# A change to a kernel

A Trainium2 kernel in raw Bass. Each change is traced through the code before it is run; then its result is given, and at the end why.

## The inputs

From the reference program:

~~~python
D_MODEL = 1024
BATCH = 1
SEQ = 256
DEPTH = 2
CTX_LEN = 256
GRID_W = 64
EPS = 1e-6
MLA_HEADS = 4
MLA_Q_RANK = 256
MLA_KV_RANK = 128
MLA_NOPE = 64
MLA_ROPE = 32
MLA_V = 64
ROPE_BASE = 10000.0
Q_BLOCK = 128
NA_HEADS = 4
NA_DIM = 64
NA_KR = 8
NA_KC = 16
ML_HEADS = 4
ML_QK = 64
ML_V = 128
ML_CHUNK = 128
N_EXPERTS = 16
D_EXPERT = 1024
EC_FACTOR = 2
MLA_W = MLA_HEADS * MLA_V
NA_W = NA_HEADS * NA_DIM
ML_W = ML_HEADS * ML_V
IN_SIZES = (MLA_Q_RANK, MLA_KV_RANK, MLA_ROPE,
            NA_W, NA_W, NA_W,
            ML_HEADS * ML_QK, ML_HEADS * ML_QK, ML_W, ML_W, 4 * ML_HEADS,
            3 * D_MODEL)
D_IN = sum(IN_SIZES)
kernel_name = 'hybrid_mla_natten_mlstm_ecmoe_diffusion'
_drawn_inputs = setup_inputs
def setup_inputs(seed: int = 0) -> dict:
    key = jax.random.key(seed)
    ks = iter(jax.random.split(key, 32))
    nrm = lambda shape, scale: jax.random.normal(next(ks), shape, jnp.float32) * scale
    L, D = DEPTH, D_MODEL
    f_bias = jnp.linspace(3.0, 6.0, ML_HEADS)
    gate_base = jnp.concatenate([jnp.zeros(ML_HEADS), f_bias, jnp.zeros(ML_HEADS), f_bias])
    return {
        'x': nrm((BATCH, SEQ, D), 1.0),
        'c': nrm((BATCH, D), 1.0),
        'ctx': nrm((BATCH, CTX_LEN, D), 1.0),
        'c_ctx': nrm((D,), 1.0),
        'w_mod': nrm((L, D, 6 * D), 0.5 * D ** -0.5),
        'b_mod': nrm((L, 6 * D), 0.02),
        'g_pre1': 1.0 + nrm((L, D), 0.02),
        'g_post1': 1.0 + nrm((L, D), 0.02),
        'g_pre2': 1.0 + nrm((L, D), 0.02),
        'g_post2': 1.0 + nrm((L, D), 0.02),
        'w_in': nrm((L, D, D_IN), D ** -0.5),
        'g_q': 1.0 + nrm((L, MLA_Q_RANK), 0.02),
        'g_kv': 1.0 + nrm((L, MLA_KV_RANK), 0.02),
        'w_uq': nrm((L, MLA_Q_RANK, MLA_HEADS, MLA_NOPE + MLA_ROPE), MLA_Q_RANK ** -0.5),
        'w_ukv': nrm((L, MLA_KV_RANK, MLA_HEADS, MLA_NOPE + MLA_V), MLA_KV_RANK ** -0.5),
        'rpb': nrm((L, NA_HEADS, 2 * NA_KR - 1, 2 * NA_KC - 1), 0.1),
        'b_ml_gates': gate_base + nrm((L, 4 * ML_HEADS), 0.1),
        'g_ml': 1.0 + nrm((L, ML_W), 0.02),
        'w_br_mla': nrm((L, MLA_W, D), MLA_W ** -0.5),
        'w_br_na': nrm((L, NA_W, D), NA_W ** -0.5),
        'w_br_ml': nrm((L, ML_W, D), ML_W ** -0.5),
        'w_out': nrm((L, D, D), D ** -0.5),
        'w_router': nrm((L, D, N_EXPERTS), D ** -0.5),
        'w_e1': nrm((L, N_EXPERTS, D, D_EXPERT), D ** -0.5),
        'w_e3': nrm((L, N_EXPERTS, D, D_EXPERT), D ** -0.5),
        'w_e2': nrm((L, N_EXPERTS, D_EXPERT, D), D_EXPERT ** -0.5),
    }
def setup_inputs(seed=0):
    import zlib
    import numpy as np
    out = dict(_drawn_inputs(seed))
    spreads = {}
    factors = {'g_post2': 3.091, 'g_q': 7.716, 'g_kv': 2.715, 'rpb': 5.281}
    for name, (base, spread) in spreads.items():
        noise = np.random.default_rng([zlib.crc32(name.encode()), seed]).standard_normal(out[name].shape)
        drawn = base * np.exp(spread * noise) if base else spread * noise
        out[name] = jnp.asarray(drawn.astype(out[name].dtype))
    for name, factor in factors.items():
        out[name] = (out[name] * factor).astype(out[name].dtype)
    return out
~~~

## The kernel

This version passes the check below. Parts that the changes do not touch are left out, as marked.

~~~python
from contextlib import ExitStack
import numpy as np
import concourse.bass as bass
from concourse import mybir
F32 = mybir.dt.float32
ALU = mybir.AluOpType
ACT = mybir.ActivationFunctionType
AX = mybir.AxisListType
P = 128
D = 1024
KD = D // P
CTX = 256
# ... lines 13 to 25 left out
N_EXP = 16
CAP = 32
GROUP = P // CAP
# ... lines 29 to 43 left out
class Layer:
    def __init__(self, n):
        self.n = n
        self.streams = [0, 1] if n == 0 else [1]
        self.chunks = [2 * s + c for s in self.streams for c in range(2)]
        self.t0 = self.chunks[0] * P
        self.tq = slice(self.t0, T)
        self.nt = len(self.chunks)
        self.ns = len(self.streams)
        self.units = [(kind, 2 * hp + i, t) for kind in ("mla", "na") for hp in range(HEADS // 2) for t in self.chunks
                      for i in range(2)]
        self.pairs = [(h, d) for h in range(HEADS) for d in range(2)]
        self.M = CAP * self.ns
        self.NT = P // self.M
        self.NW = D // self.NT
UNITS0, PAIRS0 = 32, 8
LAYER0 = dict(
    params_mg=16, params=64, wgp_ready=1, wuqr_ready=1, v_ones=1, rel_loaded=16 * 2 * HEADS, rel_ready=1,
    n1_rstd=4, n1_xn=4, n1_tr=KD, n1_lat=KD, n1_ctx=KD, n2_rstd=4, router_scaled=1, shift_ready=1, xt_lo=4, xt_hi=4, xt_act=4, xt_dve=4,
    abs_f=1, log1p=1, rows_ready=1, rows_tr=1, cols_ready=1, sc_ready=HEADS, e1_ready=4 * PAIRS0,
    exp_done=4 * PAIRS0, p_ready=PAIRS0, num_ready=2 * PAIRS0, num_used=2 * PAIRS0, head_rstd=1, hn_ready=1,
    hm_tr=HEADS, mlstm_out=HEADS, hm_taken=HEADS, lowrank_ready=1, roped=1,
    attn_score=UNITS0, attn_max=UNITS0, attn_exp=UNITS0, attn_p=UNITS0, attn_tr=UNITS0, attn_pt=UNITS0,
# ... lines 67 to 73 stand in the diff
def before(name, l):
    return LAYER0[name] * l
SUMMED = [{2: 6, 3: 15}, {}]
FIRST_GROUP = (1, 5)
FIRST_SUMMED = [[(0, 1), (), (2,), (3, 4, 5), (6, 7), (), ()], [(), (0, 1, 2), (3, 4), (5,), (6, 7), (), ()]]
def mods_summed(l, u):
    return [(o, u - first) for o, first in SUMMED[l].items() if first <= u < first + KD]
HALVES = (range(4), range(4, 8))
FIRST_DONE = ("first_", "")
def weight_loads(layer):
    loads = [("modcols", q, k) for q in range(2) for k in range(KD)] if layer == 0 else []
    for c, ks in zip((C_MQ, C_MK, C_MV, C_MV + BLK, C_NQ, C_NK, C_NV), FIRST_SUMMED[layer]):
        if c in (C_NQ, C_NV):
            loads.append(("max", layer, int(c == C_NV)))
        if layer or c not in (C_MQ, C_MK):
            loads.append(("in", layer, c, BLK))
        loads += [("mod", *MOD_GROUPS[FIRST_GROUP[layer]], k) for k in ks]
    loads += [("in", layer, C_CKV, C_NQ - C_CKV)]
    loads += [("in", layer, c, BLK) for c in (C_CQ, C_MO, C_MO + BLK)]
    loads += [("in", layer, C_BG + m * D, BLK) for m in range(3)]
    loads += [("branch", layer, jp) for jp in range(2)]
# ... lines 95 to 112 left out
PROJECTION_BANK, BANK_USED_BY = [], []
def _assign_banks():
    turn = 0
    for i, name in enumerate(FIRST_PROJECTIONS + (ORDERS[0] + ORDERS[1])[len(FIRST_PROJECTIONS):]):
        if i < len(FIRST_PROJECTIONS):
            b = (4, 7, 0, 1, 2, 3)[i]
        elif i >= len(PROJECTIONS) and name in ("mk0", "mk1"):
            b = 4 + 2 * int(name[2])
        elif i == len(PROJECTIONS):
            b = 5
        elif name[:2] in ("nq", "nk", "nv"):
            b = 7
        else:
            b = turn % 4
            turn += 1
        same = [i for i, c in enumerate(PROJECTION_BANK) if c == b]
        BANK_USED_BY.append(same[-1] if same else None)
        PROJECTION_BANK.append(b)
_assign_banks()
def pj_index(l, name):
    if l == 0 and name in FIRST_PROJECTIONS:
# ... lines 134 to 139 stand in the diff
        EXPERT_LOADS += [(_e, m, q) for m in range(2) for q in range(4)]
    if _e:
        EXPERT_LOADS += [(_e - 1, 2, q) for q in range(4)]
BASE = []
_n = 0
for _l in range(2):
    BASE.append(_n)
    _n += len(ring_loads(_l)) + len(EXPERT_LOADS)
SPARE = [{14: "yg", 17: "xst1", 20: "ya0", 23: "ya1", 56: "mix0", 72: "mix1", 88: "mix2", 104: "mix3", 120: "held", 136: "mixer_consts",
          40: "old_rows", 152: "params"},
         {2: "ctx_rows", 5: "mixer_consts", 8: "old_rows", 11: "ya0", 14: "mix0", 17: "yg", 20: "mix1", 23: "mix2",
          26: "mix3", 29: "merged_end", 32: "ya1", 35: "gains", 38: "held", 41: "params"}]
SPARE_ORDER = [[120, 56, 72, 88, 104, 20, 136], [23, 14, 17, 152, 40], [2, 5, 38, 8, 11], [14, 20, 23, 26], [29, 32, 17, 35, 41]]
SLOT_OF, PREVIOUS, USE = [], [], []
def _assign_slots():
    turn, last, count = 0, {}, {f"mix{i}": 2 for i in range(4)}
    for l in range(2):
        spare = [None] * len(ring_loads(l)) + [SPARE[l].get(j) for j in range(len(EXPERT_LOADS))]
        for name in spare:
            slot = name
# ... lines 160 to 162 left out
            PREVIOUS.append(last.get(slot))
            last[slot] = len(SLOT_OF)
# ... lines 165 to 171 left out
def gate_block(l, n):
    return BASE[l] + ring_loads(l).index(("in", l, C_BG + n % 3 * D + n // 3 * BLK, BLK))
def order_of(n):
    return EARLY_ORDER if n < EARLY else LATE_ORDER
def product_done(l, n, name):
    return before("products", l) + 7 * n + 1 + order_of(n).index(name)
# ... lines 178 to 193 left out
def max_load(layer, u):
    return BASE[layer] + ring_loads(layer).index(("max", layer, u // 4))
# ... lines 196 to 207 left out
def expert_load(l, e, m, q):
    return BASE[l] + len(ring_loads(l)) + EXPERT_LOADS.index((e, m, q))
def backbone(nc, x, c, ctx, c_ctx, w_mod, b_mod, g_pre1, g_post1, g_pre2, g_post2, w_in, g_q, g_kv, w_uq, w_ukv,
             rpb, b_ml_gates, g_ml, w_br_mla, w_br_na, w_br_ml, w_out, w_router, w_e1, w_e3, w_e2, rope, out):
    with ExitStack() as stack:
# ... lines 213 to 215 left out
        def sem(name):
            if name not in sems:
                sems[name] = stack.enter_context(nc.semaphore(name))
            return sems[name]
        layers = [Layer(0), Layer(1)]
        X = sb("X", 4, D)
# ... lines 222 to 235 left out
        iota = sb("iota", CAP)
# ... lines 237 to 267 left out
        ctx_acc = X[:, 0:2, :].rearrange("p a d -> p (a d)")
# ... lines 269 to 308 left out
        hots, Srs, Sgs = ([view(19968 + 512 * b, 2, 2, P), view(19200 + 256 * b, 1, 2, P)] for b in range(3))
        mod4_acc = [view(at, 512) for at in (13312, 13824, 21504, 22912)]
        XTs = [view(8192, 4, KD, P), view(6144, 4, KD, P)]
        XSTs = [[view(8192 + 2048 * b, KD, GROUP, 64) for b in range(2)],
                [view(8192 + 1024 * b, KD, GROUP, 32) for b in range(2)]]
# ... lines 314 to 319 left out
        aff = view(22016, 4, N_EXP)
        lg = view(22080, 4, N_EXP)
# ... lines 322 to 328 left out
        shl = view(23488, 2, N_EXP)
# ... lines 330 to 348 left out
        ps = stack.enter_context(nc.psum_tensor("ps", [P, 8, 512], F32))
# ... lines 350 to 353 left out
        spare_slots = {"held": held[:, :], **{f"mix{i}": view(SLOT * i, SLOT) for i in range(4)},
                       "ctx_rows": X[:, 0:2, :].rearrange("p a d -> p (a d)"), "mixer_consts": mixer_consts[:, 0:SLOT],
# ... lines 356 to 369 left out
        def _(sp):
            for s, src in ((1, x), (0, ctx)):
                sp.dma_start(X[:, 2 * s:2 * s + 2, :], src.rearrange("a (c p) d -> p (a c) d", p=P)).then_inc(sem("x_loaded"), 16)
# ... lines 373 to 422 left out
            for l in range(2):
                n_ring, n_expert = BASE[l], BASE[l] + len(ring_loads(l))
                for (kind, lw, *a), j in issue_order(l):
# ... lines 426 to 441 left out
                    if kind == "branch":
# ... lines 443 to 452 left out
                        cols = slice(jp * BLK, (jp + 1) * BLK)
# ... lines 454 to 490 left out
            for n_out, (s, cols) in enumerate(((0, slice(0, D)), (1, slice(0, 512)), (1, slice(512, D)))):
                sp.wait_ge(sem("x_post2"), before("x_post2", 1) + n_out + 1)
                sp.dma_start(out[0, s * P:(s + 1) * P, cols], X[:, 2 + s, cols]).then_inc(sem("out_stored"), 16)
            sp.wait_ge(sem("out_stored"), 48)
        @block.gpsimd
        def _(pool):
# ... lines 497 to 595 left out
            own(pool.iota(iota[:, :], pattern=[[1, CAP]], base=0, channel_multiplier=0,
# ... lines 597 to 600 left out
            def router_load(l):
                for q in range(4):
                    pool.dma_start(wrt[:, 2 * q:2 * q + 2, 0:N_EXP],
# ... lines 604 to 712 left out
            def router_weights(l):
# ... lines 714 to 717 left out
                for s in layers[l].streams:
                    for kh in range(2):
                        ks = slice(4 * kh, 4 * kh + 4)
                        sc = modT[:, l, SC2 // 2, :, 2 * (SC2 % 2) + kh, s:s + 1]
                        sh = modT[:, l, SH2 // 2, :, 2 * (SH2 % 2) + kh, s:s + 1]
                        own(pool.tensor_tensor(wrs[:, s, ks, :], wrt[:, ks, :], sc.to_broadcast([P, 4, 2 * N_EXP]), ALU.mult))
                        own(pool.tensor_tensor(wsh[:, s, ks, :], wrt[:, ks, 0:N_EXP], sh.to_broadcast([P, 4, N_EXP]), ALU.mult))
                pool.nop().then_inc(sem("router_scaled"), 1)
            for l, L in enumerate(layers):
# ... lines 727 to 729 left out
                for g in range(GROUPS):
                    pool.wait_ge(sem("hot_ready"), before("hot_ready", l) + 2 * L.ns * (g + 1))
                    if g:
                        pool.wait_ge(sem("gt_tr"), before("gt_tr", l) + g)
                    for si in range(L.ns):
                        for c2 in range(2):
                            g_ = aff[:, c2 * L.ns + si, GROUP * g:GROUP * (g + 1)].rearrange("p (e j) -> p e j", j=1)
                            own(pool.tensor_tensor(Sgs[l][:, si, c2, :].rearrange("p (e j) -> p e j", e=GROUP),
                                                   hots[l][:, si, c2, :].rearrange("p (e j) -> p e j", e=GROUP),
                                                   g_.to_broadcast([P, GROUP, CAP]), ALU.mult))
                    pool.nop().then_inc(sem("weighted"), 1)
# ... lines 741 to 751 left out
        def _(pe):
# ... lines 753 to 760 left out
            def keep_busy(n, cols):
                for _ in range(n):
                    pe.matmul(ps[:, 1, 0:cols], ident[:, :], X[:, 3, 0:cols], start=True, stop=True)
# ... lines 764 to 804 left out
            def mod_turn(o):
# ... lines 806 to 810 left out
                for b in range(4):
                    cols = slice(128 * b, 128 * b + 128) if g == 0 else paired(b)
# ... lines 813 to 851 left out
            for l, L in enumerate(layers):
# ... lines 853 to 866 left out
                else:
                    def h1_turn(t):
                        for k in range(KD):
                            mm = pe.matmul(ps[:, post_bank(t) + k // 4, k % 4 * P:(k % 4 + 1) * P], X[:, t, k * P:(k + 1) * P],
# ... lines 871 to 942 left out
                else:
# ... lines 944 to 947 left out
                    for j in range(2):
                        feature_major(l, f"mk{j}", w_mk, j, slice(CTX, T), j == 1)
# ... lines 950 to 1015 left out
                for u, (h, d) in enumerate(L.pairs):
# ... lines 1017 to 1021 left out
                    if u < 4:
                        feature_major(l, ("nq", "nk")[u // 2] + str(u % 2), na_w, u % 2, (tq, slice(0, T))[u // 2], False)
# ... lines 1024 to 1034 left out
                feature_major(l, "ckv", w, 0, slice(0, T), False)
# ... lines 1036 to 1116 left out
                def gate_matmul(n, p, k, w):
# ... lines 1118 to 1121 left out
                    A, B, C = (ps[:, b, 0:L_TOKENS[l] // 2] for b in product_banks(n))
# ... lines 1123 to 1194 left out
                def branch_product(u, wb):
                    jp, m, half = u // 6, u // 2 % 3, u % 2
                    cols = slice(half * P, (half + 1) * P)
# ... lines 1198 to 1262 left out
                def turn_rows(j):
# ... lines 1264 to 1275 left out
                    for k in range(KD):
                        if k == 4 and j == L.nt - 1:
                            pe.wait_ge(sem("x_post1"), before("x_post1", l) + j + 1)
                        mm = transpose(ps[:, b + k // 4, k % 4 * P:(k % 4 + 1) * P], X[:, t, paired(k)], P)
# ... lines 1280 to 1292 left out
                def logit_sums(js):
                    pe.wait_ge(sem("lgT_ready"), before("lgT_ready", l) + (2 if js[-1] == L.nt - 1 else 1))
                    for j in js:
                        t = L.chunks[j]
                        at = (t % 2 * L.ns + L.streams.index(t // 2)) * N_EXP
                        mm = pe.matmul(ps[:, parts_bank(L, j) + 1, at:at + N_EXP], lgT[:, t * P:(t + 1) * P], sum4[:, 0:N_EXP],
# ... lines 1299 to 1306 left out
                firsts, last = list(range(L.nt - 1)), [L.nt - 1]
                logit_parts(firsts)
                logit_parts(last)
                logit_sums(firsts)
                logit_sums(last)
                if l:
                    keep_clock(5, 7)
                else:
                    pe.wait_ge(sem("mod_part"), 4 * KD)
                    pe.wait_ge(sem("mod_row"), 4)
                    for j in range(4):
                        mm = pe.matmul(ps[32 * j:32 * j + 32, 6, :], pick[:, 1, :], mod4_acc[j], start=True, stop=True)
                    mm.then_inc(sem("mod_summed"), 1)
                R = N_EXP * L.ns
                pe.wait_ge(sem("choice_ready"), before("choice_ready", l) + 1)
                for c2 in range(2):
                    mm = transpose(ps[0:R, 2, c2 * P:(c2 + 1) * P],
                                   aff[:, c2 * L.ns:(c2 + 1) * L.ns, :].rearrange("p s e -> p (s e)"), P)
                mm.then_inc(sem("choice_tr"), 1)
                keep_busy(6, 512)
                pe.wait_ge(sem("choice_ready"), before("choice_ready", l) + 2)
                for c2 in range(2):
                    mm = transpose(ps[:, 3, 32 * c2:32 * c2 + R], csum[0:R, c2 * P:(c2 + 1) * P], R)
                mm.then_inc(sem("choice_tr"), 1)
# ... lines 1331 to 1355 stand in the diff
                    for si in range(L.ns):
                        for c2 in range(2):
                            mm = transpose(ps[:, 4, (2 * si + c2) * P:(2 * si + c2 + 1) * P],
                                           Sgs[l][:, si, c2, :], P)
                    mm.then_inc(sem("gt_tr"), 1)
                def scatter(g):
                    pe.wait_ge(sem("y_taken"), before("y_taken", l) + (g + 1) * GROUP)
                    pe.wait_ge(sem("gt_ready"), before("gt_ready", l) + g + 1)
                    pe.wait_ge(sem("ya_added"), before("ya_added", l) + 1 + NB_ * g)
                    for o in range(NB_):
                        si, c2, half = o // 4, (o // 2) % 2, o % 2
                        if o >= 4:
                            pe.wait_ge(sem("ya_added"), before("ya_added", l) + NB_ * g + (o - 4 + 2))
                        pe.matmul(ps[:, 4 + o % 4, :], GT[:, si, c2 * P:(c2 + 1) * P], Yg[:, si, half * 512:(half + 1) * 512],
                                  start=True, stop=True).then_inc(sem("scattered"), 1)
                def sums_into_banks(os):
                    for o in os:
                        si, c2, half = o // 4, (o // 2) % 2, o % 2
                        mm = pe.matmul(ps[:, final_bank(L, o), :], ident[:, :],
                                       Ya[:, 2 * L.streams[si] + c2, half * 512:(half + 1) * 512],
                                       start=True, stop=False, skip_group_check=True)
                def last_scatter():
                    for o in range(NB_):
                        si, c2, half = o // 4, (o // 2) % 2, o % 2
                        if o < 2:
                            pe.wait_ge(sem("y_taken"), before("y_taken", l) + N_EXP + half)
                            pe.wait_ge(sem("y_half"), 2 * l + half + 1)
                        if o == 7:
                            sums_into_banks((7,))
                        pe.matmul(ps[:, final_bank(L, o), :], GT[:, si, c2 * P:(c2 + 1) * P], Yg[:, si, half * 512:(half + 1) * 512],
# ... lines 1386 to 1393 stand in the diff
                        w = next_slot().rearrange("p (k n) -> p k n", k=2)
                        if q == 0 and e:
                            if m == 0:
                                pe.wait_ge(sem("silu"), before("silu", l) + e)
                            else:
                                pe.wait_ge(sem("hid_ready"), before("hid_ready", l) + e)
                        for k in range(2):
                            kk = 2 * q + k
                            for j in range(NT):
                                mm = pe.matmul(ps[M * j:M * j + M, m, 0:NW], XSTs[l][e // GROUP % 2][:, kk, e % GROUP, 0:M],
                                               w[:, k, j * NW:(j + 1) * NW], start=kk == 0, stop=kk == KD - 1)
                        mm.then_inc(used, 1)
                def turn_units(e):
                    pe.wait_ge(sem("hid_ready"), before("hid_ready", l) + e + 1)
                    for b in range(nb):
                        mm = transpose(ps[:, 2, b * P:(b + 1) * P], hids[l][:, paired(b)], P)
                    mm.then_inc(sem("hid_tr"), 1)
                def expert_out(e):
                    if e == N_EXP - 1 and L.ns == 2:
                        sums_into_banks((4, 5))
                    pe.wait_ge(sem("hidT_ready"), before("hidT_ready", l) + e + 1)
                    if e == N_EXP - 1 and L.ns == 2:
                        sums_into_banks((6,))
                    if e:
                        pe.wait_ge(sem("y_taken"), before("y_taken", l) + e)
                    for q in range(4):
                        w = next_slot().rearrange("p (k n) -> p k n", k=2)
                        last = e == N_EXP - 1 and q == 3
                        for k, j in [(k, j) for j in range(NT) for k in range(2)] if last else [(k, j) for k in range(2) for j in range(NT)]:
                            kk = 2 * q + k
                            mm = pe.matmul(ps[M * j:M * j + M, 3, 0:NW],
                                           hidTs[l][:, (kk % nb) * P + (kk // nb) * M:(kk % nb) * P + (kk // nb) * M + M],
                                           w[:, k, j * NW:(j + 1) * NW], start=kk == 0, stop=kk == KD - 1)
                            if last and k == 1 and j < NT - 1:
                                mm.then_inc(sem("y_parts"), 1)
# ... lines 1429 to 1435 stand in the diff
                    if e:
                        turn_units(e - 1)
                    g, at = divmod(e, GROUP)
                    if e == N_EXP - 2:
                        pe.wait_ge(sem("ya_added"), before("ya_added", l) + 1 + NB_ * (GROUPS - 1))
                        spread_gate2()
                    if at == 1 and g:
                        if l == 0 and g == 1:
                            pe.wait_ge(sem("mod_col"), 5)
                        scatter(g - 1)
                    pieces = gather_pieces(L, g + 1)
                    if at == 2 and g + 1 < GROUPS:
                        gather(g + 1, pieces[1:2])
                    if at == 3 and g + 1 < GROUPS:
                        turn_gates(g)
                        if l == 0 and g == 0:
                            mod_turn(4)
                    if e == N_EXP - 1:
                        pe.wait_ge(sem("gt_ready"), before("gt_ready", l) + GROUPS)
# ... lines 1455 to 1460 stand in the diff
                        expert_out(e - 1)
                    if e == N_EXP - 2:
                        turn_gates(GROUPS - 1)
                        sums_into_banks((1, 2, 3))
                    if at == 1 and g + 1 < GROUPS:
                        gather(g + 1, pieces[0:1])
                    if at == 2 and g + 1 < GROUPS and L.ns == 2:
                        gather(g + 1, pieces[3:4])
                last_scatter()
        @block.scalar
        def _(act):
            done = [0]
            def own(ins):
                done[0] += 1
                ins.then_inc(sem("act_own"), 1)
                act.wait_ge(sem("act_own"), done[0])
            def copy(o, i):
                return act.activation(o, i, ACT.Copy)
            def rstd(o, i, n):
                own(act.activation(o, i, ACT.Ln, bias=eps_t[:, 0:1], scale=1.0 / n))
# ... lines 1481 to 1488 left out
            def norm_stat(which, t, junk):
                own(act.activation(junk, X[:, t, :], ACT.Square, accum_out=stat[:, t:t + 1]))
# ... lines 1491 to 1519 left out
            for l, L in enumerate(layers):
# ... lines 1521 to 1615 left out
                for j, (name, n_) in ((1, ("ckv_sum", P)), (0, ("cq_sum", Q_RANK))):
                    b = bank(l, name)
                    cols = tq if j == 0 else slice(0, T)
# ... lines 1619 to 1644 left out
                half1, half2 = (slice(L.t0 + L_TOKENS[l] // 2 * i, L.t0 + L_TOKENS[l] // 2 * (i + 1)) for i in range(2))
                def part_copy(n, name, g0, g1):
                    if name in ("P2", "P7", "P3"):
                        return
                    A, B, C = (ps[:, b, 0:L_TOKENS[l] // 2] for b in product_banks(n))
# ... lines 1650 to 1719 left out
                def parts_taken(js, n):
                    cols = slice(L.chunks[js[0]] * P, (L.chunks[js[-1]] + 1) * P)
                    act.wait_ge(sem("logit_parts"), before("logit_parts", l) + n)
                    copy(lgT[:, cols], ps[:, parts_bank(L, js[-1]), cols]).then_inc(sem("lgT_ready"), 1)
                for j in range(nt - 1):
                    rows_turned(j)
                if nt == 2:
                    rows_turned(1)
                tl = L.chunks[-1]
                act.wait_ge(sem("x_post1"), before("x_post1", l) + nt)
                own(act.activation(junk_y, X[:, tl, :], ACT.Square, accum_out=stat[:, tl:tl + 1]))
                if nt == 4:
                    rows_turned(3)
                rstd(stat[:, tl:tl + 1], stat[:, tl:tl + 1], D).then_inc(sem("n2_rstd"), 1)
                parts_taken(list(range(nt - 1)), 1)
                parts_taken([nt - 1], 2)
                act.wait_ge(sem("lg_shift"), before("lg_shift", l) + 1)
                act.activation(lg[:, 0:2 * L.ns, :], lg[:, 0:2 * L.ns, :], ACT.Exp).then_inc(sem("lg_exp"), 1)
                act.preload_act_table(ACT.Silu)
                NW = L.NW
                def scale_rows(g):
                    for si, s in enumerate(L.streams):
                        for c2 in range(2):
# ... lines 1743 to 1759 stand in the diff
                def gates_turned(g):
                    act.wait_ge(sem("gt_tr"), before("gt_tr", l) + g + 1)
# ... lines 1762 to 1774 stand in the diff
                    if e == N_EXP:
                        exp_ln()
                        for j in (1, 3):
                            if j * CAP // L.M < L.NT - 1:
                                act.wait_ge(sem("y_parts"), before("y_parts", l) + j * CAP // L.M + 1)
                            else:
                                act.wait_ge(used, expert_load(l, N_EXP - 1, 2, 3) + 1)
                            si, at = y_piece(L, j)
                            copy(Yg[3 * CAP:4 * CAP, si, at:at + NW], ps[j * CAP:(j + 1) * CAP, 3, 0:NW])\
                                .then_inc(sem("y_half"), 1)
                    g, at = divmod(e, GROUP)
                    if e == N_EXP - 2:
                        gate2_taken(G2s[l])
                        gates_turned(GROUPS - 1)
                    if at == 1 and g + 1 < GROUPS:
                        scale_rows(g + 1)
                    if at == 2 and g + 1 < GROUPS and L.ns == 2:
                        gathered_ctx(g + 1)
                    if at == 3 and g + 1 < GROUPS:
                        gates_turned(g)
                        if l == 0 and g == 0:
                            mod_cols(4)
                def post_last(j):
                    act.wait_ge(sem("scattered"), before("scattered", l) + 4 * L.ns * (GROUPS - 1) + 2 * (j + 1))
# ... lines 1799 to 1804 left out
                def post_halves(j):
                    t = L.chunks[j]
                    at, part = stat[:, 40 + t:41 + t], stat[:, 48 + j:49 + j]
                    for half in range(2):
                        act.wait_ge(sem("scattered"), before("scattered", l) + 4 * L.ns * (GROUPS - 1) + 2 * j + half + 1)
# ... lines 1810 to 1833 left out
        def _(dve):
# ... lines 1835 to 1839 left out
            def first_mod_row(q):
                cols = slice(256 * q, 256 * q + 256)
# ... lines 1842 to 1854 left out
            def mod_part(o, k):
                lw = 1 if o == 5 else 0
                n = BASE[lw] + ring_loads(lw).index(("mod", *MOD_GROUPS[o], k))
# ... lines 1858 to 1871 left out
            def mod4_part(k):
# ... lines 1873 to 1876 left out
                for j in range(4):
                    cols = slice(512 * j, 512 * j + 512)
# ... lines 1879 to 1884 left out
            def norm_rows(t):
                dve.wait_ge(sem("n1_rstd"), t + 1)
                dve.tensor_scalar(xn1[:, t, :], X[:, t, :], stat[:, t:t + 1], None, ALU.mult).then_inc(sem("n1_xn"), 1)
# ... lines 1888 to 1899 left out
            for l, L in enumerate(layers):
# ... lines 1901 to 1924 left out
                fg = slice(64, 128)
# ... lines 1926 to 1936 left out
                for d in range(2):
                    rows = slice(32 * d, 32 * d + 32)
# ... lines 1939 to 2062 left out
                def row_max(i):
# ... lines 2064 to 2071 left out
                    dve.tensor_reduce(stat[:, 32 + i % 2:33 + i % 2], ps[:, i % 2, 0:n_], AX.X, ALU.max, negate=True)\
# ... lines 2073 to 2086 left out
                half1, half2 = (slice(L.t0 + L_TOKENS[l] // 2 * i, L.t0 + L_TOKENS[l] // 2 * (i + 1)) for i in range(2))
                def gate_add(n, quarter, g0, g1):
                    A, B, C = (ps[:, b, 0:L_TOKENS[l] // 2] for b in product_banks(n))
                    early_ = n < EARLY
                    last, src, dst, copied = dict(C11=("P2", B, g0[:, half1], 1), C12=("P3", C, g1[:, half1], 2 if early_ else 3),
                                                  C22=("P7", A, g1[:, half2], 3), C21=("P7", A, g0[:, half2], 4))[quarter]
                    dve.wait_ge(sem("products"), product_done(l, n, last))
# ... lines 2094 to 2155 left out
                def post1(j, t):
# ... lines 2157 to 2159 left out
                    for nb in range(4):
                        o = 4 * j + nb
                        cols = slice(nb * BLK, (nb + 1) * BLK)
                        dve.wait_ge(sem("wo_squared"), before("wo_squared", l) + o + 1)
                        if nb == 3 and j == nt - 1:
                            dve.wait_ge(sem("shift_ready"), l + 1)
                            dve.tensor_reduce(shl[:, 0:ns, :], ps[:, 6, 0:P * ns].rearrange("p (s k e) -> p s e k", s=ns, k=KD),
                                              AX.X, ALU.add).then_inc(sem("shift_taken"), 1)
                        if nb == 3:
                            dve.tensor_reduce(stat[:, 40 + t:41 + t], stat[:, 16 + 4 * t:20 + 4 * t], AX.X, ALU.add)\
# ... lines 2170 to 2175 left out
                    if j == nt - 1:
                        dve.scalar_tensor_tensor(out=X[:, t, 0:512], in0=Ym[:, t, 0:512], scalar=stat[:, 40 + t:41 + t],
                                                 in1=X[:, t, 0:512], op0=ALU.mult, op1=ALU.add).then_inc(sem("x_half"), 1)
                    rest = slice(512 if j == nt - 1 else 0, D)
                    dve.scalar_tensor_tensor(out=X[:, t, rest], in0=Ym[:, t, rest], scalar=stat[:, 40 + t:41 + t], in1=X[:, t, rest],
                                             op0=ALU.mult, op1=ALU.add).then_inc(sem("x_post1"), 1)
                    dve.wait_ge(sem("x_post1"), before("x_post1", l) + j + 1)
                R = N_EXP * ns
                lgs, af = lg[:, 0:2 * ns, :], aff[:, 0:2 * ns, :]
                def logits_of(j):
                    t = L.chunks[j]
                    si = L.streams.index(t // 2)
# ... lines 2188 to 2190 left out
                    dve.scalar_tensor_tensor(out=lg[:, a, :], in0=ps[:, parts_bank(L, j) + 1, a * N_EXP:(a + 1) * N_EXP],
# ... lines 2192 to 2205 left out
                def per_token(at):
                    return stat[:, at:at + 2 * ns].rearrange("p (a e) -> p a e", e=1).to_broadcast([P, 2 * ns, N_EXP])
                own(dve.tensor_reduce(stat[:, 52:52 + 2 * ns], lgs, AX.X, ALU.max, negate=True))
                dve.tensor_tensor(lgs, lgs, per_token(52), ALU.add).then_inc(sem("lg_shift"), 1)
                dve.wait_ge(sem("lg_exp"), before("lg_exp", l) + 1)
                own(dve.tensor_reduce(stat[:, 56:56 + 2 * ns], lgs, AX.X, ALU.add))
# ... lines 2212 to 2217 left out
                for r in range(CAP // 8):
                    own(dve.max(top8[0:R, :], wk[r % 2][0:R, :]))
                    own(dve.match_replace(wk[(r + 1) % 2][0:R, :], top8[0:R, :], wk[r % 2][0:R, :], -1.0))
                own(dve.tensor_scalar(msk[0:R, :], wk[0][0:R, :], 0.0, None, ALU.is_lt))
                own(dve.tensor_tensor_scan(out=affT[0:R, :], data0=ones[0:R, 0:1].to_broadcast([R, SEQ]), data1=msk[0:R, :],
                                           initial=0.0, op0=ALU.mult, op1=ALU.add))
                own(dve.tensor_tensor(csum[0:R, :], affT[0:R, :], msk[0:R, :], ALU.mult))
                dve.tensor_scalar(csum[0:R, :], csum[0:R, :], -1.0, None, ALU.add).then_inc(sem("choice_ready"), 1)
                dve.wait_ge(sem("choice_tr"), before("choice_tr", l) + 2)
                own(dve.tensor_copy(pmT[:, :, 0:R], ps[:, 3, 0:64].rearrange("p (c r) -> p c r", c=2)[:, :, 0:R]))
                io = iota[:, :].rearrange("p (a j) -> p a j", a=1).to_broadcast([P, GROUP, CAP])
                def one_hot(g):
                    if g:
                        dve.wait_ge(sem("weighted"), before("weighted", l) + g)
                        dve.wait_ge(sem("rows_scaled"), before("rows_scaled", l) + 2 * ns * g)
                    for si in range(ns):
                        for c2 in range(2):
                            at = si * N_EXP + GROUP * g
                            pm = pmT[:, c2, at:at + GROUP].rearrange("p (e j) -> p e j", j=1).to_broadcast([P, GROUP, CAP])
                            dve.tensor_tensor(hots[l][:, si, c2, :].rearrange("p (e j) -> p e j", e=GROUP), io, pm, ALU.is_equal)\
                                .then_inc(sem("hot_ready"), 1)
                one_hot(0)
# ... lines 2240 to 2252 stand in the diff
                def scatter_add(g):
                    for o in range(NB_):
                        si, c2, half = o // 4, (o // 2) % 2, o % 2
# ... lines 2256 to 2262 stand in the diff
                        one_hot(g + 1)
                    if at == 1 and g:
                        scatter_add(g - 1)
                    if at == 2 and g + 1 < GROUPS:
                        gathered_lat(g + 1)
                    if e < N_EXP:
                        dve.wait_ge(sem("silu"), before("silu", l) + e + 1)
# ... lines 2270 to 2275 stand in the diff
                                dve.wait_ge(sem("y_parts"), before("y_parts", l) + j * CAP // L.M + 1)
                            else:
                                dve.wait_ge(used, expert_load(l, N_EXP - 1, 2, 3) + 1)
                            si, at = y_piece(L, j)
                            dve.tensor_copy(Yg[3 * CAP:4 * CAP, si, at:at + NW], ps[j * CAP:(j + 1) * CAP, 3, 0:NW])\
                                .then_inc(sem("y_taken"), 1)
                    elif e:
                        ee = (e - 1) % GROUP
                        dve.wait_ge(used, expert_load(l, e - 1, 2, 3) + 1)
                        for j in range(4):
                            si, at = y_piece(L, j)
                            ins = dve.tensor_copy(Yg[ee * CAP:(ee + 1) * CAP, si, at:at + NW],
                                                  ps[j * CAP:(j + 1) * CAP, 3, 0:NW])
                        ins.then_inc(sem("y_taken"), 1)
                def scaled(j):
                    t = L.chunks[j]
                    if j % 2 == 0:
                        dve.wait_ge(sem("g2_taken"), before("g2_taken", l) + j + 2)
                    dve.wait_ge(sem("post2_squared"), 2 + j)
                    b = final_bank(L, 2 * j)
                    own(dve.tensor_tensor(Ya[:, t, :], ps[:, b:b + 2, :].rearrange("p b n -> p (b n)"), G2s[l][:, t // 2, :], ALU.mult))
                def scaled_halves(j):
# ... lines 2298 to 2300 left out
                    for half in range(2):
                        dve.wait_ge(sem("post2_squared"), before("post2_squared", l) + 2 * j + half + 1)
                        cols = slice(half * 512, half * 512 + 512)
                        own(dve.tensor_tensor(Ya[:, t, cols], ps[:, final_bank(L, 2 * j + half), :], G2s[l][:, t // 2, cols], ALU.mult))
                def residual(j):
                    t = L.chunks[j]
                    dve.wait_ge(sem("post2_rstd"), before("post2_rstd", l) + j + 1)
                    for cols in (slice(0, 512), slice(512, D)) if t == 3 and l else (slice(0, D),):
                        dve.scalar_tensor_tensor(out=X[:, t, cols], in0=Ya[:, t, cols], scalar=stat[:, 40 + t:41 + t], in1=X[:, t, cols],
# ... lines 2310 to 2320 left out
                    h1_bank(1, 0)
                    h1_bank(0, 1)
                    scaled(2)
                    residual(2)
                    scaled(3)
                    residual(3)
                    diagonal(2)
                    diagonal(3)
                    h1_bank(2, 0)
                    h1_bank(3, 0)
def mod_streams(o):
    return (1,) if o == 5 else (0, 1)
def post_bank(t):
    return (4, 6, 0, 2)[t]
def turned_bank(L, j):
    return ((2, 6) if L.nt == 2 else (4, 6, 0, 4))[j]
def parts_bank(L, j):
    return ((4, 0) if L.nt == 2 else (2, 2, 2, 6))[j]
def final_bank(L, o):
    si, c2, half = o // 4, (o // 2) % 2, o % 2
    return (post_bank(2 * si + c2) if L.ns == 2 else 4 + 2 * c2) + half
# ... lines 2342 to 2349 stand in the diff
    return [0, 1] + [s for s in (2, 3) if (s <= t if d == 0 else s >= t)]
def span(L, d, s):
    if L.n and s < 2:
        return 2, 4, 2 * P if d else P
    if d == 0:
        return s, 4, 0
    if s < 2:
        return 0, 4, P - s * P
    return 2, s + 1, P if s == 2 else 0
def paired(b):
    return slice(2 * P * (b // 2) + b % 2, 2 * P * (b // 2) + 2 * P, 2)
def turned_rows(a):
    return a.rearrange("p (r c) -> p r c", c=GRID_W)[:, :, ::-1]
def y_piece(L, j):
    return (j % 2, (j // 2) * L.NW) if L.ns == 2 else (0, j * L.NW)
_INS = ['x', 'c', 'ctx', 'c_ctx', 'w_mod', 'b_mod', 'g_pre1', 'g_post1', 'g_pre2', 'g_post2', 'w_in', 'g_q', 'g_kv',
        'w_uq', 'w_ukv', 'rpb', 'b_ml_gates', 'g_ml', 'w_br_mla', 'w_br_na', 'w_br_ml', 'w_out',
        'w_router', 'w_e1', 'w_e3', 'w_e2']
def kernel(**inputs):
    import numpy as _np
    import concourse.bacc as _bacc
# ... lines 2371 to 2385 left out
~~~

## The check

Each version is built for the chip and then run in the instruction-level simulator with its race detector on. The run must end, and the outputs must be finite and agree with the reference within bounds. A version can fail by a data race, a semaphore race, a deadlock, NaN or inf, wrong values, a read of memory that it has not written, or a refusal by the build. The simulator fills memory that was never written with NaN and refuses most reads of bytes that still belong to an earlier tile.

## Change 1, to the kernel above

~~~diff
--- before.py
+++ after.py
@@ -67,7 +67,7 @@
     attn_v=UNITS0 // 2, attn_o=UNITS0 // 2, weight_sums=48, products=84, part_copied=48, gate_added=45, token_sums=4, mg_sig=24, mg_branch=24, mg_used=24, merged=KD,
     wo_ready=16, wo_squared=16, wo_taken=16, post1_summed=4, g2_ready=4, g2_taken=4, post1_rstd=4, post2_rstd=4,
     x_post1=4, x_post2=4, logit_parts=2, lgT_ready=2, logits=2, logits_used=4, lg_shift=1, lg_exp=1, choice_ready=2, choice_tr=2,
-    hot_ready=16, rows_scaled=16, weighted=4, gathered=16, gt_tr=4, gt_ready=4, xs_lat=8, xs_ctx=8, silu=N_EXP,
+    hot_ready=16, rows_scaled=16, weighted=4, gathered=20, gt_tr=4, gt_ready=4, xs_lat=10, xs_ctx=10, silu=N_EXP,
     hid_ready=N_EXP, hid_tr=N_EXP, hidT_ready=N_EXP, y_taken=N_EXP + 1, y_parts=1,
     scattered=32, ya_added=25, post2_squared=5,
 )
@@ -134,6 +134,7 @@
         return FIRST_PROJECTIONS.index(name)
     return l * len(PROJECTIONS) + ORDERS[l].index(name)
 GROUPS = N_EXP // GROUP
+FIRST_TWO, LAST_TWO = slice(0, 2), slice(2, GROUP)
 EXPERT_LOADS = []
 for _e in range(N_EXP + 1):
     if _e < N_EXP:
@@ -1331,25 +1332,26 @@
                 keep_busy(3, 256)
                 M, NT, NW = L.M, L.NT, L.NW
                 nb, NB_ = NW // P, 4 * L.ns
-                def gather(g, pieces):
-                    pe.wait_ge(sem("rows_scaled"), before("rows_scaled", l) + 2 * L.ns * (g + 1))
+                def gather(g, pieces, es=slice(0, GROUP)):
+                    pe.wait_ge(sem("rows_scaled"), before("rows_scaled", l) + (2 * L.ns * (g + 1) if g else 2))
                     if g >= 2:
                         pe.wait_ge(sem("ya_added"), before("ya_added", l) + 1 + NB_ * (g - 1))
                     for b, si in pieces:
                         s = L.streams[si]
                         if l == 0 and g == 0 and s:
                             pe.wait_ge(sem("mod_row"), 5)
+                            pe.wait_ge(sem("rows_scaled"), 4)
                         for i in range(4):
                             k = 4 * b + i
                             for c2 in range(2):
-                                mm = pe.matmul(ps[:, 4 + 2 * s + b, i * P:(i + 1) * P], X[:, 2 * s + c2, paired(k)],
-                                               Srs[l][:, si, c2, :], start=c2 == 0, stop=c2 == 1)
+                                mm = pe.matmul(ps[:, 4 + 2 * s + b, i * P + CAP * es.start:i * P + CAP * es.stop], X[:, 2 * s + c2, paired(k)],
+                                               Srs[l][:, si, c2, CAP * es.start:CAP * es.stop], start=c2 == 0, stop=c2 == 1)
                         mm.then_inc(sem("gathered"), 1)
                 def turn_gates(g):
                     pe.wait_ge(sem("weighted"), before("weighted", l) + g + 1)
                     if g == GROUPS - 1:
                         pe.wait_ge(sem("g2_taken"), before("g2_taken", l) + 2 * L.ns)
-                    last = 2 * min(g + 2, GROUPS)
+                    last = 2 * min(g + 2, GROUPS) + 2
                     pe.wait_ge(sem("xs_lat"), before("xs_lat", l) + last)
                     if L.ns == 2:
                         pe.wait_ge(sem("xs_ctx"), before("xs_ctx", l) + last)
@@ -1386,8 +1388,8 @@
                                   start=False, stop=True, skip_group_check=True).then_inc(sem("scattered"), 1)
                 def expert_in(e, m):
                     for q in range(4):
-                        if e % GROUP == 0 and m == 0:
-                            x_at = 2 * (e // GROUP) + q // 2 + 1
+                        if (e % GROUP == 0 or e == 2) and m == 0:
+                            x_at = 2 * (e // GROUP) + (2 if e else 0) + q // 2 + 1
                             pe.wait_ge(sem("xs_lat"), before("xs_lat", l) + x_at)
                             if L.ns == 2:
                                 pe.wait_ge(sem("xs_ctx"), before("xs_ctx", l) + x_at)
@@ -1429,7 +1431,7 @@
                         mm.then_inc(used, 1)
                         if e == N_EXP - 1 and l == 1 and q < 3:
                             keep_busy(1, 512)
-                gather(0, gather_pieces(L, 0))
+                gather(0, gather_pieces(L, 0), FIRST_TWO)
                 for e in range(N_EXP + 1):
                     if e < N_EXP:
                         expert_in(e, 0)
@@ -1455,6 +1457,8 @@
                         sums_into_banks((0,))
                     if e < N_EXP:
                         expert_in(e, 1)
+                    if e == 0:
+                        gather(0, gather_pieces(L, 0), LAST_TWO)
                     if at == 2 and g + 1 < GROUPS and L.ns == 2:
                         gather(g + 1, pieces[2:3])
                     if e:
@@ -1743,17 +1747,17 @@
                             n = 2 * L.ns * g + 2 * si + c2
                             act.wait_ge(sem("hot_ready"), before("hot_ready", l) + n + 1)
                             if g and si == 0 and c2 == 0:
-                                act.wait_ge(sem("gathered"), before("gathered", l) + 2 * L.ns * g)
+                                act.wait_ge(sem("gathered"), before("gathered", l) + 2 * L.ns * (g + 1))
                             t = 2 * s + c2
                             act.activation(Srs[l][:, si, c2, :], hots[l][:, si, c2, :], ACT.Identity, scale=stat[:, t:t + 1])\
                                 .then_inc(sem("rows_scaled"), 1)
-                def gathered_ctx(g):
+                def gathered_ctx(g, es=slice(0, GROUP)):
                     for k in range(KD):
                         b, i = divmod(k, 4)
                         if i == 0:
-                            act.wait_ge(sem("gathered"), gathered_by(L, g, b, 0))
-                        ins = act.activation(XSTs[l][g % 2][:, k, :, 0:CAP],
-                                             ps[:, 4 + b, i * P:(i + 1) * P].rearrange("p (e j) -> p e j", e=GROUP),
+                            act.wait_ge(sem("gathered"), gathered_by(L, g, b, 0, es))
+                        ins = act.activation(XSTs[l][g % 2][:, k, es, 0:CAP],
+                                             ps[:, 4 + b, i * P + CAP * es.start:i * P + CAP * es.stop].rearrange("p (e j) -> p e j", j=CAP),
                                              ACT.Identity, bias=mod_col(l, SH2, k, 0), scale=mod_col(l, SC2, k, 0))
                         if i == 3:
                             ins.then_inc(sem("xs_ctx"), 1)
@@ -1762,13 +1766,15 @@
                     copy(GT[:, 0:L.ns, :], ps[:, 4, 0:256 * L.ns].rearrange("p (s t) -> p s t", s=L.ns)).then_inc(sem("gt_ready"), 1)
                 scale_rows(0)
                 if L.ns == 2:
-                    gathered_ctx(0)
+                    gathered_ctx(0, FIRST_TWO)
                 for e in range(N_EXP + 1):
                     if e < N_EXP:
                         act.wait_ge(used, expert_load(l, e, 0, 3) + 1)
                         if e:
                             act.wait_ge(sem("hid_ready"), before("hid_ready", l) + e)
                         act.activation(sghs[l][:, 0:NW], ps[:, 0, 0:NW], ACT.Silu).then_inc(sem("silu"), 1)
+                    if e == 0 and L.ns == 2:
+                        gathered_ctx(0, LAST_TWO)
                     if e:
                         act.wait_ge(sem("hid_tr"), before("hid_tr", l) + e)
                         copy(hidTs[l][:, 0:NW], ps[:, 2, 0:NW]).then_inc(sem("hidT_ready"), 1)
@@ -2240,13 +2246,13 @@
                 if l == 0:
                     mod_row(4)
                 NW, NB_ = L.NW, 4 * ns
-                def gathered_lat(g):
+                def gathered_lat(g, es=slice(0, GROUP)):
                     for k in range(KD):
                         b, i = divmod(k, 4)
                         if i == 0:
-                            dve.wait_ge(sem("gathered"), gathered_by(L, g, b, ns - 1))
-                        ins = dve.tensor_scalar(XSTs[l][g % 2][:, k, :, (ns - 1) * CAP:ns * CAP],
-                                                ps[:, 6 + b, i * P:(i + 1) * P].rearrange("p (e j) -> p e j", e=GROUP),
+                            dve.wait_ge(sem("gathered"), gathered_by(L, g, b, ns - 1, es))
+                        ins = dve.tensor_scalar(XSTs[l][g % 2][:, k, es, (ns - 1) * CAP:ns * CAP],
+                                                ps[:, 6 + b, i * P + CAP * es.start:i * P + CAP * es.stop].rearrange("p (e j) -> p e j", j=CAP),
                                                 mod_col(l, SC2, k, 1), mod_col(l, SH2, k, 1), ALU.mult, ALU.add)
                         if i == 3:
                             ins.then_inc(sem("xs_lat"), 1)
@@ -2256,7 +2262,7 @@
                         y = Ya[:, 2 * L.streams[si] + c2, half * 512:(half + 1) * 512]
                         dve.wait_ge(sem("scattered"), before("scattered", l) + g * NB_ + (o + 1))
                         dve.tensor_tensor(y, y, ps[:, 4 + o % 4, :], ALU.add).then_inc(sem("ya_added"), 1)
-                gathered_lat(0)
+                gathered_lat(0, FIRST_TWO)
                 for e in range(N_EXP + 1):
                     g, at = divmod(e, GROUP)
                     if at == 0 and g + 1 < GROUPS:
@@ -2270,6 +2276,8 @@
                         dve.wait_ge(used, expert_load(l, e, 1, 3) + 1)
                         dve.tensor_tensor(hids[l][:, 0:NW], sghs[l][:, 0:NW], ps[:, 1, 0:NW], ALU.mult)\
                             .then_inc(sem("hid_ready"), 1)
+                    if e == 0:
+                        gathered_lat(0, LAST_TWO)
                     if e == N_EXP:
                         for j in (0, 2):
                             if j * CAP // L.M < L.NT - 1:
@@ -2342,8 +2350,8 @@
 def gather_pieces(L, g):
     order = [(b, si) for b in range(2) for si in range(L.ns)] if g == 0 else [(b, si) for si in reversed(range(L.ns)) for b in range(2)]
     return order
-def gathered_by(L, g, b, si):
-    return before("gathered", L.n) + 2 * L.ns * g + gather_pieces(L, g).index((b, si)) + 1
+def gathered_by(L, g, b, si, es):
+    return before("gathered", L.n) + 2 * L.ns * (g + (1 if g or es.start else 0)) + gather_pieces(L, g).index((b, si)) + 1
 def keys_of(t, d):
     if t < 2:
         return [s for s in range(2) if (s <= t if d == 0 else s >= t)]
~~~

### Trace

1. The diff, hunk by hunk.
 - LAYER0: `gathered` 16 to 20, `xs_lat` and `xs_ctx` 8 to 10.
 - New slices FIRST_TWO and LAST_TWO.
 - PE `gather`: new `es` argument, column ranges of banks 4 to 7 and of Srs, a weaker `rows_scaled` wait for g=0 and an extra wait for s=1; `turn_gates` adds 2 to `last`.
 - `expert_in`: extra `xs_lat`/`xs_ctx` waits at e=2.
 - PE loop: first gather covers FIRST_TWO, and a LAST_TWO gather follows `expert_in(0, 1)`.
 - ACT: the `gathered` wait in `scale_rows`, `gathered_ctx` with `es`, and a LAST_TWO call after silu of e=0.
 - DVE: `gathered_lat` with `es`, and a LAST_TWO call after `hid_ready` of e=0.
 - `gathered_by` gets `es`.

2. Totals. Layer 0 has ns=2. Group 0 increments `gathered` 4+4 times and groups 1 to 3 four times each, 20 in all. `xs_lat` rises by 2 per call over five calls, 10; `xs_ctx` likewise. The layer-1 bases of 20 and 10 agree.

3. `gathered_by`. In layer 0, FIRST_TWO gives 1 to 4. LAST_TWO has es.start=2, so it gives 5 to 8. Group 1 gives 4*2 + index + 1 = 9 to 12 and group 3 gives 17 to 20. In layer 1 (ns=1) these are 20+1..2, 20+3..4, and 20+5..6 for g=1. All match PE's increment order.

4. Is Srs complete before the first gather? In layer 0, `rows_scaled` >= 2 covers si=0, c2=0,1. Piece (0,0) reads only si=0. Piece (0,1) has s=1 and waits for 4. Layer 1 has only two Srs blocks, so base+2 is all of them. Later groups use 4*(g+1) or 2*(g+1), as before. Closed.

5. Is Srs overwritten before the LAST_TWO gather reads it? `scale_rows(1)` runs at e=1 and waits for `gathered` >= 4*(1+1) = 8, which includes all LAST_TWO pieces. For g=3 it waits for 16, the count after group 2. In layer 1 it waits for 20+4. Closed. The hots buffer is rewritten by `one_hot(1)` after `rows_scaled` 4, and PE does not read hots here.

6. Shapes and accumulation. `i * P + CAP * es.start` gives i*128+0..64, then i*128+64..128. Srs is cut to 64 columns, so the sizes match. The ACT and DVE rearranges with j=32 give [P,2,32], against XST `[:, k, es, 0:CAP]`, also [P,2,32]. Each c2 pair opens and closes before the next; the PSUM page says a start clears bits over the bank but not data, so finished columns survive.

7. Does the LAST_TWO gather write banks still being read for FIRST_TWO? PE passed `expert_in(0, 0)`, where q=0,1 wait `xs_lat` and `xs_ctx` >= 1 and q=2,3 wait >= 2. Both FIRST_TWO reads of every bank are done. Layer 1 uses banks 6 and 7 only, covered by `xs_lat`. Closed.

8. Do experts 0 and 1 read XST bytes that LAST_TWO is writing? They read e%GROUP 0 and 1, while LAST_TWO writes indices 2 and 3. Expert 2 has `x_at` = 0+2+q//2+1 = 3,3,4,4, the right counts. Expert 4 uses 2+2+1 = 5,6, group 1's increments. `turn_gates(0)` waits for 2*2+2 = 6, and `turn_gates(3)` for 10. Closed.

9. Deadlock? ACT does silu for e=0, then waits for `gathered` 5 and 7. PE reaches that gather after `expert_in(0, 1)`, which has no `silu` wait at e=0. DVE waits for silu 1, then for `used` from PE's `expert_in(0, 1)`, then increments `hid_ready` to 1 and enters LAST_TWO. `scale_rows(1)` follows on ACT and needs 8, already on PE's path. There is no cycle.

10. Next overwrite of the gather banks: does group 1's first gather wait for the LAST_TWO reads of group 0? At e=1, at==1, PE runs `gather(g + 1, pieces[0:1])`. For g=1 the order is reversed in si: in layer 0 the piece is (0,1), bank 4+2*1+0 = 6; in layer 1 it is (0,0) with s=1, also bank 6. Inside it PE waits `rows_scaled` 8; the `ya_added` wait needs g >= 2. The readers of bank 6 for LAST_TWO are DVE's k=0..3 in `gathered_lat(0, LAST_TWO)`, signalled by `xs_lat` 3. PE's first wait for `xs_lat` 3 is `expert_in(2, 0)`, one trip later.

11. Could another wait order it indirectly? PE's waits from the LAST_TWO gather to that write:
 - `expert_in(1, 0)`: `silu` 1, from ACT.
 - `turn_units(0)` and `expert_in(1, 1)`: `hid_ready` 1, which DVE increments just before LAST_TWO.
 - `expert_out(0)`: `hidT_ready` 1, from ACT. ACT's chain is `hid_ready` 1 and `hid_tr` 1, and no `y_taken` wait applies at e=0.
 - `rows_scaled` 8: ACT waits for `hot_ready` 8 and `gathered` 8. `hot_ready` 8 comes from `one_hot(1)`, at the top of DVE's e=0 trip and before LAST_TWO; `gathered` 8 is PE's own.
 None of these stands after DVE's read of bank 6. The next DVE signals, such as `hid_ready` 2, are not awaited by PE before this write. The weight-load waits on the sync queue are partly left out; the printed lines supply no edge there.

12. Why did the earlier arrangement have the order? All of group 0 was read before `expert_in(0, 0)` finished, through `xs_lat` 2. Moving half of the reads past `hid_ready` 1 leaves that wait covering only the first half. The new write to columns 0..512 of bank 6 overlaps the exact bytes at i*128+64..128 that DVE reads. The Trainium skill's PSUM page also makes TensorE writing and VectorE reading one bank and quadrant at once a collision.

13. Bank 4 for contrast: group 1's ctx piece is gathered at e=2, after `xs_ctx` 4. Bank 7 is written after `expert_in(2, 0)` too. Only bank 6 is exposed, in both layers.

14. Weighing: counts, shapes, Srs reuse and progress all hold. The open fault is the unordered DVE read of bank 6 against PE's group-1 gather at e=1. Expert 1's weights take time, so the data may well arrive correctly, but the missing order exists on every schedule and a race detector is expected to report it first in layer 0. The forecast is a data race.

Verdict before the run: it fails with a data race (chance of passing: 9 in 100).

### Result

The version failed with a data race.

~~~text
PsumBankConflict: PSUM bank conflict (core 0): PE WRITE(ps) and the earlier DVE READ(ps) both use PSUM bank 6, partitions 0-31, and nothing orders them: the earlier instruction is DVE instruction #561 and engine PE is only synchronized with DVE instructions through #557.
Prior Instruction I-11375 : DVE TensorScalarPtr out=[dt.float32@arena_set+9120:[[23568, 128], [64, 2], [1, 32]]] in=[dt.float32@ps_set+3520:[[4096, 128], [1, 64]], dt.float32@modT_set+89:[[192, 128], [1, 1]], dt.float32@modT_set+61:[[192, 128], [1, 1]]] op0=AluOpType.mult reverse0=False op1=AluOpType.add reverse1=False apply_transpose=False is_tensor_scalar_addr=False is_scalar_tensor_tensor=False is_tensor_tensor_scan=False negate_second_output=False  update:S[xs_lat]++1
Current Instruction I-3889 :  PE Matmult wait:S[rows_scaled]>=8 out=[dt.float32@ps_set+3072:[[4096, 128], [1, 128]]] in=[dt.float32@arena_set+20736:[[23568, 128], [1, 128]], dt.float32@X_set+2048:[[4096, 128], [2, 128]]] start_tensor_calc=True stop_tensor_calc=False tile_size=(128, 128) tile_position=(0, 0) 
~~~

## Trying a fix

Steps 10 to 13 found this fault. DVE #561 is the i=3 read at `ps` 3520, bank 6, raising `xs_lat` to 3; #557 is `hid_ready` 1. The PE write at 3072 knows only `rows_scaled` 8. Group 1's `gather` must wait for `xs_lat` 3 in both layers.

~~~diff
--- before.py
+++ after.py
@@ -1335,4 +1335,6 @@
                 def gather(g, pieces, es=slice(0, GROUP)):
                     pe.wait_ge(sem("rows_scaled"), before("rows_scaled", l) + (2 * L.ns * (g + 1) if g else 2))
+                    if g == 1:
+                        pe.wait_ge(sem("xs_lat"), before("xs_lat", l) + 3)
                     if g >= 2:
                         pe.wait_ge(sem("ya_added"), before("ya_added", l) + 1 + NB_ * (g - 1))
~~~

Count 3 follows all four LAST_TWO reads of bank 6. DVE reaches it after `gathered` counts that PE has already produced, so no cycle arises. Bank 7 and the context banks are written after `expert_in(2, 0)` has waited for count 4. No increment or buffer changes. The remaining risk is a second fault hidden in left-out waits, perhaps on spare slots; the printed reuse orders look complete, so passing is likely. Chance of passing: 87 in 100.

The patched version passed the check.

The run confirms that the `xs_lat` wait closes the race and that nothing else fails; the patched version was not run on a chip. It cures the fault at the count of bank 6's last read, giving up only the overlap of those reads with group 1's first gather. The wait could also stand before `gather(g + 1, pieces[0:1])`. "knows only `rows_scaled` 8" is too narrow: PE is also synchronized with DVE through #557.

## Why change 1 failed

The deciding rule is on the Trainium skill's PSUM page and in the message: two engines on one bank and quadrant must be ordered. The page says the chip does not arbitrate, so an overlap in time would raise an error or corrupt reads. Whether they overlap on a chip was not run.

The PE write also covers the bytes that DVE has still to read, so a write that came wholly before the read would give wrong values without any overlap in time.

The trace in hindsight. The forecast was right, by the true cause. Steps 10 and 11 decided it, and both hold. Step 11 rested partly on left-out weight-load waits; the message settles that they give PE no order past DVE #557. Step 13 named no second fault: bank 7 and the ctx banks are written after `expert_in(2, 0)`, whose waits reach 4. The message names one pair of instructions, and the same exposure in layer 1 rests on the code; the `xs_lat` wait of the patched version stands in both layers.

To carry over. When a read of PSUM banks is split and its second half is moved past a semaphore increment, find the next write to each bank and check that some wait of the writing engine before that write can pass only after the second half's reads of that bank are done, directly or through another engine.
